# A change to a kernel

A Trainium2 kernel in raw Bass. Each change is traced through the code before it is run; then its result is given, and at the end why.

## The inputs

From the reference program:

~~~python
D_MODEL = 1024
BATCH = 1
SEQ = 256
DEPTH = 2
CTX_LEN = 256
GRID_W = 64
F_GROUPS = 4
F_GROUP_DIM = D_MODEL // 16
F_WIDTH = F_GROUPS * F_GROUP_DIM
G_HEADS = 4
G_HEAD_DIM = D_MODEL // 16
G_WIDTH = G_HEADS * G_HEAD_DIM
CHUNK = 128
A_HEADS = 8
A_NOPE = D_MODEL // 16
A_ROPE = D_MODEL // 32
A_V = D_MODEL // 16
A_QK = A_NOPE + A_ROPE
A_WIDTH = A_HEADS * A_V
Q_LORA = D_MODEL // 4
KV_LORA = D_MODEL // 8
MIX_WIDTH = F_WIDTH + G_WIDTH + A_WIDTH
IN_WIDTH = 2 * F_WIDTH + 3 * G_WIDTH + Q_LORA + KV_LORA + A_ROPE + A_WIDTH
ROPE_BASE = 10000.0
EPS = 1e-6
Q_BLOCK = 128
DEPTH_2 = 1
HEAD_DIM = 64
N_HEADS = 8
DILATED_GROUPS = ((128, 1), (512, 4), (2048, 16))
N_GROUPS = len(DILATED_GROUPS)
ATTN_WIDTH = N_HEADS * HEAD_DIM
CONV_CHANNELS = 512
CONV_WIDTH = 31
D_FF = -(-8 * D_MODEL // (3 * 256)) * 256
ROPE_THETA = 10000.0
BLOCK = 128
LN_EPS = 1e-5
QKV_COLS = N_GROUPS * 3 * ATTN_WIDTH
IN_COLS = QKV_COLS + 2 * CONV_CHANNELS + 2 * D_MODEL
def setup_inputs(seed=0):
    out = dict(first_inputs(seed))
    for name, value in second_inputs(seed + 1).items():
        if name != "x":
            out[name + "_2"] = value
    return out
def setup_inputs(seed=0):
    import zlib
    import numpy as np
    out = dict(_drawn_inputs(seed))
    spreads = {}
    factors = {'ctx': 5.461,
     'b_mod': 5.493,
     'norm_g': 7.166,
     'g_ln_g': 8.0,
     'g_bs': 8.0,
     'q_a_g': 8.0,
     'w_uq': 2.822,
     'kv_a_g': 8.0,
     'q_norm_g': 8.0,
     'k_norm_g': 8.0,
     'conv_b_2': 200.0,
     'conv_ln_g_2': 130.523,
     'conv_ln_b_2': 200.0,
     'ln1_b_2': 2.76,
     'ln2_b_2': 2.884,
     'conv_w_2': 4.691,
     'w_conv_out_2': 3.876}
    for name, (base, spread) in spreads.items():
        noise = np.random.default_rng([zlib.crc32(name.encode()), seed]).standard_normal(out[name].shape)
        drawn = base * np.exp(spread * noise) if base else spread * noise
        out[name] = __import__('jax').numpy.asarray(drawn.astype(out[name].dtype))
    for name, factor in factors.items():
        out[name] = (out[name] * factor).astype(out[name].dtype)
    return out
~~~

## The kernel

This version passes the check below. Parts that the changes do not touch are left out, as marked.

~~~python
import math
from contextlib import ExitStack
import numpy as np
import concourse.bass as bass
from concourse import mybir
F32 = mybir.dt.float32
F32R = mybir.dt.float32r
I32 = mybir.dt.int32
ALU = mybir.AluOpType
ACT = mybir.ActivationFunctionType
AX = mybir.AxisListType
P = 128
# ... lines 13 to 15 left out
KD = D // P
# ... lines 17 to 22 left out
NHL = 5
# ... lines 24 to 26 left out
def const_layout():
    items = [
        ("cvec", 8 * 2), ("bmod", 2 * 24), ("ng", 2 * 8), ("eps", 4), ("sel", 2),
        ("ones", 128), ("ident", 128),
# ... lines 31 to 50 left out
for _nm, _w in (("fin", 256), ("fgate", 256), ("gu", 256), ("gv", 256), ("ggate", 256), ("cq", 256), ("ckv", 128), ("kr", 32), ("agate", 512)):
# ... lines 52 to 58 left out
class Sig:
    def __init__(self, sem, step=1):
        self.sem, self.step, self.n, self.at, self.counting = sem, step, 0, {}, True
    def up(self, key=None):
        self.n += self.step
        if key is not None and self.counting:
            self.at[key] = self.n
        return self.sem, self.step
    def mark(self, key):
        if self.counting:
            self.at[key] = self.n
# ... lines 70 to 76 left out
    def wait_ge(self, *points):
        top = {}
        for p in points:
            if p is not None:
                top[p[0].name] = max(top.get(p[0].name, p), p, key=lambda x: x[1])
        for name, (sem, v) in top.items():
            if v > self.seen.get(name, 0):
                self.seen[name] = v
                self.e.wait_ge(sem, v)
class Psum:
    def __init__(self, ps):
# ... lines 88 to 115 stand in the diff
        b = self.bank.get(key, 0)
        return self.ps[parts, b * 512 + at:b * 512 + at + n]
class Weights:
    def __init__(self, K):
        self.K, self.plan, self.splits, self.rank, self.of, self.given, self.given_raw = K, [], [], [], {}, {}, {}
# ... lines 121 to 123 left out
    def take(self, key, desc, n, split):
        c = self.pos
        self.pos += 1
        if c == len(self.plan):
            self.plan.append((desc, n, split))
            self.rank.append(len(self.splits))
            self.of[key] = c
            if split:
                self.splits.append(c)
        return c
# ... lines 134 to 144 left out
    def ahead(self, key, n):
        c = self.of.get(key, 0)
        for j in range(min(self.rank[c] + n + 1, len(self.splits))):
            i = self.splits[j]
            if any(not self.plan[u][2] for u in range(c, i - NRAW + 1)):
                break
# ... lines 151 to 153 left out
def geometry(K):
    G = []
    for l in range(2):
# ... lines 157 to 166 left out
        g.tiles = list(range(g.x0 // P, 4))
# ... lines 168 to 170 left out
        g.ckv = area(TT)
# ... lines 172 to 174 left out
        g.cq = area(2 * N).rearrange("p (k n) -> p k n", k=2)
# ... lines 176 to 179 left out
        g.V = area(4 * 512).rearrange("p (t n) -> p t n", t=4)
# ... lines 181 to 183 left out
        g.K = area(8 * TT).rearrange("p (h n) -> p h n", h=8)
# ... lines 185 to 213 left out
FIRST = (("cq", 0), ("cq", 1), ("ckv", 0), ("fin", 0), ("fin", 1), ("fgate", 0))
def wkey(l, nm, m):
    return (l, nm, m, 1) if l == 0 and (nm, m) in FIRST else (l, nm, m)
# ... lines 217 to 219 left out
assert sum(n for _, n in PARTS) == KF
MODS0 = ((0, 4), (0, 5), (1, 2), (1, 3), (1, 0), (1, 1))
def mod_order(jobs):
    out = []
    for i, a in enumerate(jobs):
        out.append(("g", a, 0))
        if i:
            out.append(("t", jobs[i - 1], 0))
        out += [("g", a, g) for g in (1, 2, 3)]
    out.append(("t", jobs[-1], 0))
    return out
MODSTEPS0 = mod_order(MODS0)
# ... lines 232 to 242 left out
def tensor_program(K, e):
    pe, M, A, V, LO, W, ps, C = Eng(e), K.mm, K.act, K.dve, K.lo, K.W, K.ps, K.C
    hh, hl = K.hh, K.hl
    def weights(key, desc, n, split=True):
        c = W.take(key, desc, n, split)
# ... lines 248 to 252 left out
    def lin(key, wname, l, cols, kk, xh, xl, N, xw, hold=False):
        free = ps.take(key, hold=hold)
        c, wh, wl = weights(key, (wname, l, tuple(kk), cols), len(kk) * P)
        o = ps.ap(key, N)
        pe.wait_ge(*free)
# ... lines 258 to 267 left out
    def lin_first(key, wname, l, cols, n, xh, xl, N, xw):
        free = ps.take(key, hold=True)
        c, wh, wl = weights(key, (wname, l, tuple(range(KD)), cols), KD * P)
        o = ps.ap(key, N)
        pe.wait_ge(*free)
# ... lines 273 to 280 left out
        key, c, wh, wl, n = begun
# ... lines 282 to 291 left out
    def lin_many(specs, xw):
        got = []
        for key, wname, l, cols, xh, xl, N in specs:
            free = ps.take(key)
            got.append((weights(key, (wname, l, tuple(range(KD)), cols), KD * P), free))
        for k in range(KD):
            b = slice(k * P, (k + 1) * P)
            pe.wait_ge(xw(k))
            for (key, wname, l, cols, xh, xl, N), ((c, wh, wl), free) in zip(specs, got):
                o = ps.ap(key, N)
                pe.wait_ge(*free)
                e.matmul(o, wh[:, b], xh(k), start=k == 0, stop=False, skip_group_check=True)
                e.matmul(o, wh[:, b], xl(k), start=False, stop=False, skip_group_check=True)
                if k == KD - 1:
                    e.matmul(o, wl[:, b], xh(k), start=False, stop=True, skip_group_check=True).then_inc(*M.up(key))
                    W.given[c] = M.now()
                else:
                    e.matmul(o, wl[:, b], xh(k), start=False, stop=False, skip_group_check=True)
    def lin_tm(key, wname, l, cols, n, xh, xl, tiles, per, xw, side=None):
        free = []
        for t in tiles:
            free += ps.take((*key, t))
        for g in range(0, KD, per):
            kk = range(g, min(g + per, KD))
            c, wh, wl = weights((*key, "w", g // per), (wname, l, tuple(kk), cols), len(kk) * n)
            pe.wait_ge(*free)
# ... lines 318 to 334 left out
    def mod_g(l, n, g):
        key = ("mod", l, n)
        if g == 0:
            pe.wait_ge(*ps.take(key, hold=True))
        pe.wait_ge(A["c32"])
        early = l == 0 and n in EARLY
        if early:
            i = 4 * EARLY.index(n) + g
            pe.wait_ge(K.m_in[i]["in"])
            w = K.early(i)
        else:
            c, w, _ = weights((*key, g), ("w_mod", l, (2 * g, 2 * g + 1), (512 * n, 512)), 1024, split=False)
        for j in range(2):
            k = 2 * g + j
            o = ps.ap(key, 512, parts=slice(32 * (k % 3), 32 * (k % 3) + 32))
            i = e.matmul(o, K.c32[:, 32 * k:32 * k + 32], w[:, j * 512:(j + 1) * 512], start=k < 3, stop=k > 4, skip_group_check=True)
        i.then_inc(*M.up(key if g == 3 else None))
        if not early:
            W.given[c] = M.now()
        if g == 3:
            ps.drop(key)
    def mod_t(l, n):
        key = ("modT", l, n)
        pe.wait_ge(A["row", l, n], *ps.take(key))
        for j in range(4):
            i = e.transpose(ps.ap(key, 96, P * j), K.modrow[0:96, j * P:(j + 1) * P], C("ident", 0, 96, 96))
        i.then_inc(*M.up(key))
    def mod_step(what, a, g):
        if what == "g":
            mod_g(*a, g)
        else:
            mod_t(*a)
    def token_sums(key, nt):
        pe.wait_ge(V[(*key, "acc")], *ps.take((*key, "s")))
        for j in range(nt):
            i = e.matmul(ps.ap((*key, "s"), 1, j), K.acc[:, j * P:(j + 1) * P], C("ones", 0, 1), start=True, stop=True, skip_group_check=True)
        i.then_inc(*M.up((*key, "s")))
    def spread(key, n):
# ... lines 373 to 384 stand in the diff
    def first(i, a):
        nm, m = FIRST[i]
        key = (0, nm, m)
        free = ps.take(key, hold=True) if a == 0 else ()
# ... lines 389 to 391 left out
        pe.wait_ge(*free)
# ... lines 393 to 402 left out
    for i in range(3):
        first(i, 0)
    for g in range(4):
# ... lines 406 to 418 stand in the diff
        xh, xl, XH, XL = (lambda k: hh[:, k, cs]), (lambda k: hl[:, k, cs]), (lambda k: hh[:, k, :]), (lambda k: hl[:, k, :])
        ht = lambda k: V["h", l, k]
        M.mark(("go", l))
        def spec(nm, m, full=False):
            return (l, nm, m), "w_in", l, (OFF[nm] + P * m, P), XH if full else xh, XL if full else xl, TT if full else N
        def inp(nm, m, full=False):
            key, w, l_, cols, xh_, xl_, n = spec(nm, m, full)
            lin(key, w, l_, cols, range(KD), xh_, xl_, n, ht)
        if l == 0:
# ... lines 428 to 434 stand in the diff
            pe.wait_ge(*ps.take((l, "kf")))
        lin_tm((l, "gvkr"), "w_in", l, (("gvkr",), 288), 288, XH, XL, tiles, 3, ht, side=(l, "kf") if l else None)
        pe.wait_ge(*free_st, A[l, "cqsq", 1])
        for t in tiles:
            for m in range(2):
                j = (t - tiles[0]) * P
                i = e.matmul(ps.ap(st, 1, t), K.sq[:, m * 512 + j:m * 512 + j + P], C("ones", 0, 1), start=m == 0, stop=m == 1, skip_group_check=True)
        i.then_inc(*M.up((l, "cqsum")))
        pe.wait_ge(A[l, "ckvsq"])
        for t in range(4):
            i = e.matmul(ps.ap(st, 1, 4 + t), K.acc[:, t * P:(t + 1) * P], C("ones", 0, 1), start=True, stop=True, skip_group_check=True)
        i.then_inc(*M.up(st))
        ps.drop(st)
        if l == 1:
            pe.wait_ge(A[l, "kf"], *ps.take((l, "kfT")))
# ... lines 450 to 452 left out
        def kv_proj(p):
            pe.wait_ge(K.ukv_in["ukv", l], A[l, "ckv"])
            for t in (2 * p, 2 * p + 1):
                pe.wait_ge(*ps.take((l, "kn", t)))
                e.matmul(ps.ap((l, "kn", t)), g.ckv[:, t * P:(t + 1) * P], g.wkv[:, 0:512], start=True, stop=True, skip_group_check=True).then_inc(*M.up((l, "kn", t)))
                pe.wait_ge(*ps.take((l, "v", t)))
                e.matmul(ps.ap((l, "v", t)), g.ckv[:, t * P:(t + 1) * P], g.wkv[:, 512:1024], start=True, stop=True, skip_group_check=True).then_inc(*M.up((l, "v", t)))
        def q_proj(p):
            pe.wait_ge(K.uq_in["uq", l], A[l, "cq", 1])
            for t in (2 * p, 2 * p + 1):
                pe.wait_ge(*ps.take((l, "q", t), 2))
                for cc, w in ((0, 512), (512, 256)):
                    for m in range(2):
                        i = e.matmul(ps.ap((l, "q", t), w, cc), g.cq[:, m, t * P - x0:(t + 1) * P - x0], K.uq[:, m * 768 + cc:m * 768 + cc + w],
                                     start=m == 0, stop=m == 1, skip_group_check=True)
                i.then_inc(*M.up((l, "q", t)))
        def heads_T(nm, p, x, y):
            pe.wait_ge(V[l, "rope", nm, p])
            for h0 in (0, 4):
                key = (l, nm + "T", p, y, h0)
                pe.wait_ge(*ps.take(key))
# ... lines 474 to 476 left out
        def spatial():
            c, ws, _ = weights((l, "gws"), ("g_ws", l, (0, 1, 2, 3), (0, 128)), 512, split=False)
            pe.wait_ge(V[l, "gvn"])
            for m in range(2):
                pe.wait_ge(*ps.take((l, "sp", m)))
# ... lines 482 to 488 left out
        def fourier():
            c, wf, _ = weights((l, "fmix"), ("w_fmix", l, (0, 1), (0, 256)), 512, split=False)
            pe.wait_ge(K.c1["cst"])
            for i, nm in enumerate(("c64", "s64")):
                pe.wait_ge(*ps.take((l, "w12", i)))
                e.matmul(ps.ap((l, "w12", i)), C(nm), wf, start=True, stop=True, skip_group_check=True).then_inc(*M.up((l, "w12", i)))
            W.given[c] = M.now()
            if l:
                inp("fgate", 0)
            pe.wait_ge(A[l, "w12", 1], A[l, "fin", 1])
            for t in tiles:
                pe.wait_ge(*ps.take((l, "vf", t)))
# ... lines 501 to 504 left out
            inp("fgate", 1)
            for m in range(2):
                pe.wait_ge(*ps.take((l, "dft", m)))
                for s in range(2 if l == 0 else 1):
                    o = ps.ap((l, "dft", m), 256, 256 * s)
                    q = s if l == 0 else 1
                    for t in range(2):
                        tk = 2 * q + t
                        pe.wait_ge(V[l, "vf", tk])
# ... lines 514 to 522 stand in the diff
            fourier()
            for y in range(2):
                heads_T("k", 0, 0, y)
            for y in range(2):
                heads_T("q", 0, 1, y)
            kv_proj(1)
        else:
# ... lines 530 to 532 left out
            inp("ggate", 0)
            inp("gu", 0)
            inp("ggate", 1)
# ... lines 536 to 542 left out
        def scores(i):
# ... lines 544 to 546 left out
            pe.wait_ge(*K.heads_done(l, "q", t // 2, t % 2), *K.heads_done(l, "k", 0), *(K.heads_done(l, "k", 1) if t >= 2 else []), *ps.take(key))
            e.matmul(ps.ap(key, n), g.Q[0:96, t % 2, h, :], g.K[0:96, h, 0:n], start=True, stop=True, skip_group_check=True).then_inc(*M.up(key))
        def turned(i):
            nk = 2 if items[i][0] < 2 else 4
            key = (l, "pT", i)
            pe.wait_ge(V[l, "p", i], *ps.take(key))
# ... lines 553 to 556 left out
        def values(i):
# ... lines 558 to 560 left out
            if h == 0:
                pe.wait_ge(*ps.take(key, hold=True))
# ... lines 563 to 568 left out
            n.then_inc(*M.up((l, "pv", i)))
            if h == 6:
                M.mark(key)
                ps.drop(key)
# ... lines 573 to 579 stand in the diff
            if l == 0 and i == 7:
                q_proj(1)
            if l == 0 and i == 5:
                heads_T("k", 1, 0, 0)
# ... lines 584 to 589 left out
            if steps:
                mod_step(*steps.pop(0))
# ... lines 592 to 595 left out
            if i in BESIDE[l]:
                nm, m = BESIDE[l][i]
                if nm == "gws":
                    spatial()
                    M.mark(("hread", l))
                else:
                    inp(nm, m)
            if i >= ni:
                begun.append(lin_first((l, "wout", i - ni), "w_out", l, (P * (i - ni), P), 4, xh, xl, N, mt))
        for s in steps:
            mod_step(*s)
        for b in begun:
# ... lines 608 to 620 stand in the diff
    M.mark(("go", 2))
    x2h, x2l = (lambda k: hh[:, k, 0:256]), (lambda k: hl[:, k, 0:256])
    xt = lambda k: V["x2", k]
    for m in range(4):
# ... lines 625 to 627 left out
    def heads2():
        gi, w = late.pop(0)
        for t in range(2):
            key = ("tT", gi, w, t)
            pe.wait_ge(V["turn", gi, w, t], *ps.take(key))
# ... lines 633 to 646 left out
    def scores2(i):
        qb, h = ITEMS2[i]
        w = (qb + 1) * P
        pe.wait_ge(A["heads2"], *ps.take(("s2", i), 2), *ps.take(("s2", i + 1), 2))
# ... lines 651 to 655 left out
    def turned2(i):
        n = 3 * (ITEMS2[i][0] + 1)
        key = ("p2T", i)
        pe.wait_ge(V["p2", i], *ps.take(key, 2))
# ... lines 660 to 663 left out
    def values2(i):
        qb, h = ITEMS2[i]
        nb = qb + 1
        key = ("o2", qb)
        if h == 0:
            pe.wait_ge(*ps.take(key, hold=True))
# ... lines 670 to 676 left out
        if h == 6:
            M.mark(key)
            ps.drop(key)
    def conv_sums():
        pe.wait_ge(V["cn", "acc"], *ps.take(("cn", "m")))
        e.matmul(ps.ap(("cn", "m"), 256), C("ones"), K.acc[:, 0:256], start=True, stop=True, skip_group_check=True).then_inc(*M.up(("cn", "m")))
    for i in range(19):
# ... lines 684 to 687 left out
        if i == 7:
            token_sums(("cn2",), 2)
# ... lines 690 to 700 left out
    M.mark("attn2")
    for m in range(0, KD, 2):
        c, wh, wl = weights(("ao", m), ("w_attn_out_2", 0, (0, 1, 2, 3), (P * m, 2 * P)), 1024)
        for y in range(2):
            pe.wait_ge(V["o2"], *ps.take(("ao", m + y)))
# ... lines 706 to 715 left out
    def ln_sums(nm):
        pe.wait_ge(V[nm, "acc"], *ps.take((nm, "m")))
        e.matmul(ps.ap((nm, "m"), 256), C("ones"), K.acc[:, 0:256], start=True, stop=True, skip_group_check=True).then_inc(*M.up((nm, "m")))
        pe.wait_ge(*ps.take((nm, "v")))
        for k in range(KD):
            pe.wait_ge(A[nm, "sq", k])
            z = k % 4 * 256
            e.matmul(ps.ap((nm, "v"), 256), C("ones"), K.sq[:, z:z + 256], start=k == 0, stop=k == KD - 1, skip_group_check=True).then_inc(*M.up((nm, "v", k)))
    ln_sums("ln1")
    xt3 = lambda k: V["x3", k]
    for f0, nf in PARTS:
        for f in range(nf):
            m = f0 + f
            cc = (P * m, P)
            if m == 0:
                lin_many([(("up" if w == "w_ffn_up_2" else "fg", m), w, 0, cc, x2h, x2l, 256) for w in ("w_ffn_gate_2", "w_ffn_up_2")], xt3)
# ... lines 732 to 737 left out
def scalar_program(K, e):
    ac, M, A, V, HI, W, ps, C = Eng(e), K.mm, K.act, K.dve, K.hi, K.W, K.ps, K.C
    hh, hl, XT = K.hh, K.hl, K.XT
    done = [0]
    def highs(key, n=NHL - 1):
        for j, i in W.ahead(key, n):
            if j < done[0]:
                continue
            done[0] = j + 1
            ac.wait_ge(W.landed(i), W.given.get(W.splits[j - NHL]) if j >= NHL else None)
            e.activation(W.hi(i), W.raw(i), ACT.Copy).then_inc(*HI.up(j))
    def row(l, n, prev):
        ac.wait_ge(M["mod", l, n], M[("modT", *prev)] if prev else None)
        e.activation(K.modrow[0:96, :], ps.ap(("mod", l, n), 512, parts=slice(0, 96)), ACT.Copy).then_inc(*A.up(("row", l, n)))
        ps.give(("mod", l, n), A.now())
    def mod_step(what, a, g, prev):
        if what == "g":
            highs(("mod", *a, g))
            if g == 3:
                row(*a, prev)
    def square(key, src, z, n, *after):
        ac.wait_ge(*after)
        e.activation(K.sq[:, z * 512:z * 512 + n], src, ACT.Square).then_inc(*A.up(key))
    def make_h(l, k):
        for s in range(2):
# ... lines 763 to 765 left out
            e.activation(hh[:, k, c], K.sq[:, z * 256:(z + 1) * 256], ACT.Identity, bias=K.modcol(l, 0, k, s)).then_inc(*A.up(("hh", l, k, s)))
    ac.wait_ge(K.c0["cst"], V["c32z"])
    e.activation(K.c32.rearrange("p (k n) -> p k n", n=32)[:, :, 0:2], C("cvec").rearrange("p (k n) -> p k n", n=2), ACT.Silu).then_inc(*A.up("c32"))
    for k in range(KD):
        ac.wait_ge(K.x_in[k // 2]["x"])
        square(("xsq", 0, k), XT[:, k, :], k % 2, TT, V["xadd", 0, k - 2] if k >= 2 else None)
    row(0, 2, None)
# ... lines 773 to 776 left out
    def first_h(k):
        for s in range(2):
            c = slice(256 * s, 256 * s + 256)
            ac.wait_ge(V["tmp", 0, k, s], V["mod", 0, k // 4])
            e.activation(hh[:, k, c], K.htmp[:, k, c], ACT.Identity, bias=K.modcol(0, 0, k, s)).then_inc(*A.up(("hh", 0, k, s)))
    def first_highs(i, a):
        highs((0, *FIRST[i], a), 0)
    first_highs(0, 0)
    row(0, 0, (0, 2))
# ... lines 786 to 788 left out
    row(0, 3, (0, 0))
    first_highs(5, 0)
    row(0, 1, (0, 3))
# ... lines 792 to 794 left out
    def layer(l):
        g = K.G[l]
        N, cs, x0, tiles = g.N, g.cs, g.x0, g.tiles
        A.mark(("go", l))
        bar = [M["go", l], A["go", l], V["go", l]]
        def ckv_take():
            key = (l, "ckv", 0)
            ac.wait_ge(M[key], K.c1["cst"], *bar)
            e.activation(g.ckv, ps.ap(key), ACT.Copy, scale=C("kvag", l, 1)).then_inc(*A.up((l, "ckv")))
            ac.wait_ge(M["h", l, "s"])
            e.activation(K.acc[:, :], ps.ap(key), ACT.Square).then_inc(*A.up((l, "ckvsq")))
            ps.give(key, A.now())
        def silu(nm, m, dst):
            key = (l, nm, m)
            highs(wkey(*key))
# ... lines 810 to 812 left out
        def gate(nm, m, dst):
            key = (l, nm, m)
            highs(key)
            ac.wait_ge(M[key], *bar)
            e.activation(dst, ps.ap(key, N), ACT.Tanh, scale=0.5).then_inc(*A.up(key))
        def fin(m):
            key = (l, "fin", m)
            highs(wkey(*key))
            ac.wait_ge(M[key], *bar)
            e.activation(g.fi[:, m, cs], ps.ap(key, N), ACT.Copy).then_inc(*A.up(key))
            ps.give(key, A.now())
        for m in range(2):
            highs(wkey(l, "cq", m))
        highs(wkey(l, "ckv", 0))
        for m in range(2):
            key = (l, "cq", m)
            ac.wait_ge(M[key], K.c1["cst"], *bar)
            e.activation(g.cq[:, m, :], ps.ap(key, N), ACT.Copy, scale=C("qag", 2 * l + m, 1)).then_inc(*A.up(key))
            e.activation(K.sq[:, m * 512:m * 512 + N], ps.ap(key, N), ACT.Square).then_inc(*A.up((l, "cqsq", m)))
            ps.give(key, A.now())
# ... lines 833 to 841 stand in the diff
        ac.wait_ge(M[l, "gvkr"])
        if l == 1:
            e.activation(K.rs[0:32, 0:256], ps.ap((l, "kf"), 256, parts=slice(0, 32)), ACT.Copy).then_inc(*A.up((l, "kf")))
            ps.give((l, "kf"), A.now())
# ... lines 846 to 854 left out
        def kn_take(p, x, *free):
            for y in range(2):
                t = 2 * p + y
                Xy = g.X[x][:, y * 768:(y + 1) * 768].rearrange("p (h d) -> p h d", h=8)
                ac.wait_ge(M[l, "kn", t], V[l, "stat"], *free)
                e.activation(Xy[:, :, 0:64], ps.ap((l, "kn", t)).rearrange("p (h d) -> p h d", h=8), ACT.Copy, scale=g.stat[:, 4 + t:5 + t]).then_inc(*A.up((l, "kn", t)))
                ps.give((l, "kn", t), A.now())
        def q_take(p, x, *free):
            for y in range(2):
                t = 2 * p + y
                ac.wait_ge(M[l, "q", t], V[l, "stat"], *free)
# ... lines 866 to 876 left out
        def w12():
            highs((l, "fmix"))
            for i in range(2):
                key = (l, "w12", i)
                ac.wait_ge(M[key])
                e.activation(g.W12[:, i, :, :], ps.ap(key).rearrange("p (k n) -> p k n", k=2), ACT.Copy).then_inc(*A.up(key))
                ps.give(key, A.now())
# ... lines 884 to 892 stand in the diff
            squares("k", 0, 0, 0, V[l, "krb", 0])
            q_take(0, 1, M[l, "cqsum"])
            squares("q", 0, 1, 1)
# ... lines 896 to 902 left out
        else:
# ... lines 904 to 912 left out
            highs((l, "gu", 0))
# ... lines 914 to 920 left out
        def beside(nm, m):
# ... lines 922 to 925 left out
            elif nm == "gws":
                highs((l, nm))
# ... lines 928 to 932 left out
        def exps(i):
# ... lines 934 to 937 left out
            e.activation(g.Pb[:, z * 512:z * 512 + n], ps.ap((l, "s", i), n), ACT.Exp, bias=g.stat[:, 64 + z:65 + z], accum_out=g.stat[:, 68 + z:69 + z]).then_inc(*A.up((l, "exp", i)))
# ... lines 939 to 943 left out
            e.activation(g.PT[:, y * 512:y * 512 + nk * P], ps.ap((l, "pT", i), nk * P), ACT.Copy).then_inc(*A.up((l, "pt", i)))
            ps.give((l, "pT", i), A.now())
        def out(t):
# ... lines 947 to 953 stand in the diff
            if i - 1 in BESIDE[l]:
                beside(*BESIDE[l][i - 1])
            if l == 0 and i == 0:
# ... lines 957 to 969 left out
            if steps:
                s = steps.pop(0)
                mod_step(*s, prev)
                if s[0] == "g" and s[2] == 3:
                    prev = s[1]
            if 0 <= i - 2 < ni:
                pt(i - 2)
            if i in BESIDE[l] and BESIDE[l][i][0] != "gws":
                highs((l, *BESIDE[l][i]))
# ... lines 979 to 984 left out
            if i >= ni:
                highs((l, "wout", i - ni), 4 - i + ni)
        for s in steps:
            mod_step(*s, prev)
            if s[0] == "g" and s[2] == 3:
                prev = s[1]
        for m in range(KD):
            highs((l, "wout", m))
            ac.wait_ge(V[l, "res", m])
            if l == 0:
                square(("xsq", 1, m), XT[:, m, :], m % 2, TT, V["xadd", 1, m - 2] if m >= 2 else None)
            else:
# ... lines 997 to 1005 stand in the diff
    layer(1)
    g = K.G[2]
    A.mark(("go", 2))
    ac.wait_ge(M["go", 2], A["go", 2], V["go", 2])
    e.dma_start(K.cst[:, C2_TO:C2_TO + C_N - C2_FROM], K.cpack[:, C2_FROM:C_N]).then_inc(*K.c2.up("cst"))
    for m in range(4):
        highs(("cb", m))
# ... lines 1013 to 1015 left out
        highs(("ca", m))
# ... lines 1017 to 1024 left out
    for gi in range(3):
        for w in range(3):
            for q in range(4):
                highs(("qkv", gi, w, "w", q))
# ... lines 1029 to 1037 left out
    def gate(m):
        highs(("gate", m))
# ... lines 1040 to 1042 left out
    def exps2(i):
# ... lines 1044 to 1047 left out
        e.activation(pb, pb, ACT.Exp, bias=g.st2[:, z:z + 1], scale=0.125, accum_out=g.st2[:, 4 + z:5 + z]).then_inc(*A.up(("exp2", i)))
# ... lines 1049 to 1066 left out
    for i in range(19):
# ... lines 1068 to 1076 left out
        for what, m in fills(i):
            if what == "gate":
                gate(m)
            else:
                highs((what, m))
# ... lines 1082 to 1085 left out
    for m in range(KD):
        if m % 2 == 0:
            highs(("ao", m))
        ac.wait_ge(V["mgs", m], M["attn2"])
        e.activation(hh[:, m, 0:256], g.Gt[:, m, :], ACT.Copy, scale=0.5).then_inc(*A.up(("mg", m)))
    for m in range(KD):
        highs(("wo", m))
    def ln_sums(nm):
# ... lines 1094 to 1096 left out
        for k in range(KD):
            z = k % 4 * 256
            ac.wait_ge(V[nm, "c", k], M[nm, "v", k - 4] if k >= 4 else None)
            e.activation(K.sq[:, z:z + 256], XT[:, k, XC], ACT.Square).then_inc(*A.up((nm, "sq", k)))
    ln_sums("ln1")
    def x3(k):
        z = k % 4 * 256
        e.activation(XT[:, k, XC], K.sq[:, z:z + 256], ACT.Identity, bias=C("l1b", k, 1)).then_inc(*A.up(("x3", k)))
    highs(("fg", 0))
    for k in range(KD):
        z = k % 4 * 256
        ac.wait_ge(V["x3t", k])
        e.activation(hh[:, k, 0:256], K.sq[:, z:z + 256], ACT.Identity, bias=C("l1b", k, 1)).then_inc(*A.up(("x3h", k)))
# ... lines 1110 to 1112 left out
    for f0, nf in PARTS:
        for m in range(f0, f0 + nf):
            z = m % 2 * 256
            highs(("fg", m))
# ... lines 1117 to 1119 left out
            highs(("up", m))
            ac.wait_ge(V["fu", m], M["fd", f0 - PARTS[0][1] if f0 == 8 else 8, 7] if f0 else None)
            e.activation(K.fh[:, m - f0, :], K.AF[:, 512 + z:768 + z], ACT.Copy).then_inc(*A.up(("f", m)))
        for m in range(KD):
            highs(("fd", f0, m))
    ln_sums("ln2")
    for k in range(KD):
        ac.wait_ge(V["y", k])
        e.activation(XT[:, k, XC], XT[:, k, XC], ACT.Identity, bias=C("l2b", k, 1)).then_inc(*A.up(("y", k)))
def vector_program(K, e):
    dv, M, A, V, HI, LO, W, ps, C = Eng(e), K.mm, K.act, K.dve, K.hi, K.lo, K.W, K.ps, K.C
    hh, hl, XT = K.hh, K.hl, K.XT
    done = [0]
    def lows(key, n=NHL - 2):
        for j, i in W.ahead(key, n):
            if j < done[0]:
                continue
            done[0] = j + 1
            dv.wait_ge(HI[j])
            e.tensor_tensor(W.lo(i), W.raw(i), W.hi(i), ALU.subtract).then_inc(*LO.up(j))
            W.given_raw[i] = LO.now()
# ... lines 1141 to 1150 left out
    def add_up(src, first, key, *after):
        n = src.free_size()
        a = K.acc[:, 0:n]
# ... lines 1154 to 1158 left out
    def bias(l, n):
        key = ("modT", l, n)
        o = K.mod[:, l * 48 + 8 * n:l * 48 + 8 * n + 8].rearrange("p (j s) -> p j s", s=2)
        dv.wait_ge(M[key], K.c0["cst"])
        e.tensor_reduce(o, ps.ap(key).rearrange("p (j q n) -> p j n q", j=4, q=4)[:, :, 0:2, 0:3], AX.X, ALU.add).then_inc(*V.up())
        ps.give(key, V.now())
        dv.wait_ge(V.now())
        e.tensor_tensor(o, o, C("bmod", 24 * l + 4 * n, 4).unsqueeze(2).broadcast_to([P, 4, 2]), ALU.add).then_inc(*V.up(("mod", l, n)))
        if n in (2, 3):
            dv.wait_ge(V.now())
            e.scalar_tensor_tensor(out=o, in0=o, scalar=1.0, in1=C("ng", 8 * l + 4 * (n - 2), 4).unsqueeze(2).broadcast_to([P, 4, 2]), op0=ALU.add, op1=ALU.mult).then_inc(*V.up(("mod", l, n)))
# ... lines 1170 to 1178 left out
    def h_tmp(l, k):
        for s in range(2):
            c = slice(256 * s, 256 * s + 256)
            z = (2 * k + s) % 4
            dv.wait_ge(M["h", l, "b"], V["mod", l, 2 + k // 4], V["mod", l, k // 4], V["h", l, k - 2] if k >= 2 else V["h", l, "acc"])
            e.scalar_tensor_tensor(out=K.sq[:, z * 256:(z + 1) * 256], in0=XT[:, k, c], scalar=K.modcol(l, 1, k, s), in1=ps.ap(("h", l, "b"))[:, c],
# ... lines 1185 to 1187 left out
    def h_low(l, k):
        for s in range(2):
# ... lines 1190 to 1192 left out
            e.scalar_tensor_tensor(out=hl[:, k, c], in0=K.sq[:, z * 256:(z + 1) * 256], scalar=K.modcol(l, 0, k, s), in1=hh[:, k, c], op0=ALU.add, op1=ALU.subtract).then_inc(*V.up(("h", l, k)))
# ... lines 1194 to 1200 left out
    for k in range(KD):
        add_up(K.sq[:, k % 2 * 512:k % 2 * 512 + 512], k == 0, ("xadd", 0, k), A["xsq", 0, k])
    V.mark(("h", 0, "acc"))
    rstd(("h", 0), 4, D, EPS)
    bias(0, 2)
    def first_tmp(k):
        for s in range(2):
            c = slice(256 * s, 256 * s + 256)
            dv.wait_ge(A["rb"], V["mod", 0, 2 + k // 4])
# ... lines 1210 to 1215 left out
    def first_lows(i, a):
        lows((0, *FIRST[i], a), 0)
# ... lines 1218 to 1220 left out
    bias(0, 0)
# ... lines 1222 to 1224 left out
    bias(0, 3)
# ... lines 1226 to 1228 left out
    bias(0, 1)
# ... lines 1230 to 1232 left out
    def layer(l):
        g = K.G[l]
        N, cs, x0, tiles = g.N, g.cs, g.x0, g.tiles
        V.mark(("go", l))
# ... lines 1237 to 1243 stand in the diff
        dv.wait_ge(K.c1["cst"])
        tab = []
        for i, nm in enumerate(("gqr", "gkr")):
            g32 = C(nm, 32 * l, 32)
# ... lines 1248 to 1256 left out
        V.mark((l, "tab"))
        st = ps.ap((l, "st"), 8)
        t0 = tiles[0]
        dv.wait_ge(M[l, "st"])
        e.tensor_scalar(g.stat[:, t0:4], st[:, t0:4], 1.0 / 256, EPS, ALU.mult, ALU.add).then_inc(*V.up())
        e.tensor_scalar(g.stat[:, 4:8], st[:, 4:8], 1.0 / 128, EPS, ALU.mult, ALU.add).then_inc(*V.up())
# ... lines 1263 to 1271 stand in the diff
        mu, va, vu, vw = (g.stat[:, 16 * i:16 * i + n] for i in (1, 2, 4, 5))
        dv.wait_ge(A[l, "gv", 3])
        e.tensor_reduce(mu, Gv, AX.X, ALU.add).then_inc(*V.up())
        dv.wait_ge(V.now())
# ... lines 1276 to 1288 left out
        def fourier():
            if l:
                lows((l, "fgate", 0))
# ... lines 1292 to 1295 left out
            lows((l, "fgate", 1))
# ... lines 1297 to 1301 left out
        def kv_take(p, x, *free):
            for y in range(2):
                t = 2 * p + y
                Xy = g.X[x][:, y * 768:(y + 1) * 768].rearrange("p (h d) -> p h d", h=8)
                dv.wait_ge(A[l, "gv", 3], A[l, "krT"] if l else None, *free)
# ... lines 1307 to 1314 left out
        def spatial():
# ... lines 1316 to 1323 left out
            V.mark((l, "sp"))
# ... lines 1325 to 1385 left out
        else:
# ... lines 1387 to 1399 left out
            lows((l, "ggate", 0))
            hscale("k", 1, 2, 2)
            gate("ggate", 0, g.ug[:, 0, :])
            lows((l, "gu", 0))
# ... lines 1404 to 1406 left out
            lows((l, "ggate", 1))
# ... lines 1408 to 1444 left out
            e.tensor_tensor(o3, ps.ap((l, "o", t)).rearrange("p (k n) -> p k n", k=4), o3, ALU.mult).then_inc(*V.up((l, "og", t)))
            ps.give((l, "o", t), V.now())
        def out(t):
# ... lines 1448 to 1454 stand in the diff
            else:
                lows(("mod", *a, g_))
        for i in range(ni + 3):
# ... lines 1458 to 1492 left out
            if steps:
                mod_step(*steps.pop(0))
            if 0 <= i - 3 and items[i - 3][1] == 7:
                out_gate(items[i - 3][0])
            if i in BESIDE[l] and BESIDE[l][i][0] != "gws":
                lows((l, *BESIDE[l][i]))
# ... lines 1499 to 1504 left out
            if i >= ni:
                lows((l, "wout", i - ni), min(3, 4 - i + ni))
        for s in steps:
            mod_step(*s)
        for k in range(4, 8):
            V.mark((l, "mix", k))
        for m in range(KD):
            key = (l, "wout", m)
            lows(key)
            for s in range(2):
                if s == 0 and l == 1:
                    continue
                c = slice(256 * s, 256 * s + 256)
# ... lines 1518 to 1534 stand in the diff
    g = K.G[2]
    V.mark(("go", 2))
    bar = [M["go", 2], A["go", 2], V["go", 2]]
# ... lines 1538 to 1541 left out
    taps = list(TAPS)
    def conv_taps(n):
        for _ in range(min(n, len(taps))):
# ... lines 1545 to 1551 left out
    for m in range(4):
        lows(("cb", m))
        lows(("ca", m))
# ... lines 1555 to 1560 left out
        key = ("qkv", gi, w, t)
# ... lines 1562 to 1573 left out
    for gi in range(3):
        for w in range(3):
            for q in range(4):
                lows(("qkv", gi, w, "w", q))
# ... lines 1578 to 1607 left out
    def conv_out(m):
        lows(("cout", m))
# ... lines 1610 to 1612 left out
    def conv_centre():
# ... lines 1614 to 1616 left out
        for k in range(4):
            add_up(K.sq[:, k % 2 * 512:k % 2 * 512 + 256], k == 0, ("cnadd", k), A["cnsq", k], M["cn", "m"])
        V.mark(("cn2", "acc"))
# ... lines 1620 to 1630 left out
    for i in range(19):
# ... lines 1632 to 1636 left out
        if i == 4:
            assert not taps
            for k in range(4):
                add_up(g.CV[:, k, :], k == 0, ("cn", "acc"), M["h", 1, "s"])
# ... lines 1641 to 1646 left out
        for what, m in fills(i):
            if what == "cout":
                conv_out(m)
            else:
                lows((what, m))
# ... lines 1652 to 1656 left out
    for m in range(KD):
        if m % 2 == 0:
            lows(("ao", m))
# ... lines 1660 to 1667 left out
    for m in range(KD):
        lows(("wo", m))
# ... lines 1670 to 1672 left out
        add_up(XT[:, m, XC], m == 0, ("ln1", "acc"), M["cn2", "s"])
    def ln_wide(nm):
# ... lines 1675 to 1677 left out
        v, y, w = K.rs[:, 0:256], K.rs[:, 256:512], K.acc[:, 0:256]
# ... lines 1679 to 1684 left out
    def x3_low(k):
        z = k % 4 * 256
        dv.wait_ge(A["x3h", k])
        e.scalar_tensor_tensor(out=hl[:, k, 0:256], in0=K.sq[:, z:z + 256], scalar=C("l1b", k, 1), in1=hh[:, k, 0:256], op0=ALU.add, op1=ALU.subtract).then_inc(*V.up(("x3", k)))
    dv.wait_ge(V.now())
    for k in range(KD):
        z = k % 4 * 256
        dv.wait_ge(A["x3", k - 4] if k >= 4 else None, V.now())
        e.scalar_tensor_tensor(out=K.sq[:, z:z + 256], in0=XT[:, k, XC], scalar=C("l1g", k, 1), in1=r, op0=ALU.mult, op1=ALU.mult).then_inc(*V.up(("x3t", k)))
# ... lines 1694 to 1696 left out
    for f0, nf in PARTS:
        for m in range(f0, f0 + nf):
            z = m % 2 * 256
            lows(("fg", m))
            lows(("up", m))
            h = K.AF[:, 512 + z:768 + z]
            dv.wait_ge(M["up", m], A["fg", m], V["f", m - 2] if m >= 2 else None)
            e.tensor_tensor(h, K.AF[:, z:z + 256], ps.ap(("up", m), 256), ALU.mult).then_inc(*V.up(("fu", m)))
# ... lines 1705 to 1707 left out
        for m in range(KD):
            key = ("fd", f0, m)
            lows(key)
# ... lines 1711 to 1713 left out
            if f0 + nf == KF:
                add_up(XT[:, m, XC], m == 0, ("ln2", "acc"))
# ... lines 1716 to 1719 left out
def sync_program(K, e):
# ... lines 1721 to 1728 left out
    def chunks(a, b):
        nonlocal at
        for c in range(a, b):
            _, n, split = W.plan[c]
# ... lines 1733 to 1748 left out
def build(nc, cpack, xin, wpack, wmod, wuq, wukv, out):
    with ExitStack() as ctx:
        K = State()
# ... lines 1752 to 1755 left out
        K.cpack, K.xin, K.wpack, K.wmod, K.wuq, K.wukv, K.out = cpack, xin, wpack, wmod, wuq, wukv, out
        K.NAF = 22408
        K.cst = sb("cst", [P, C_SB])
        K.XT = sb("XT", [P, KD, TT])
        K.hh = sb("hh", [P, KD, TT], F32R)
        K.hl = sb("hl", [P, KD, TT], F32R)
        K.raw = sb("raw", [P, NRAW * CH])
        K.whi = sb("whi", [P, NHL * CH], F32R)
        K.wlo = sb("wlo", [P, NHL * CH], F32R)
        K.AF = sb("AF", [P, K.NAF])
        K.wk = sb("wk", [P, 1536])
        K.sq, K.rs = K.wk[:, 0:1024], K.wk[:, 1024:1536]
        K.acc = sb("acc", [P, 512])
        K.mean = K.acc[:, 256:512]
        K.mod = sb("mod", [P, 96])
        K.modrow = sb("modrow", [P, 512])
        K.nrm = sb("nrm", [P, 12])
        K.uq = sb("uq", [P, 1536])
        K.c32 = sb("c32", [P, 256])
        K.rtab = sb("rtab", [P, 256])
        pst = ctx.enter_context(nc.psum_tensor("ps", [P, 8 * 512], F32))
        K.htmp = K.AF[:, 16384:20480].rearrange("p (k n) -> p k n", k=KD)
        K.rb = K.AF[:, 20480:20992]
        K.fh, K.fl = K.hh[:, :, 256:512], K.hl[:, :, 256:512]
        K.ch, K.cl = K.hh[:, 0:4, 256:512], K.hl[:, 0:4, 256:512]
        K.oh, K.ol = K.hh[:, 4:8, 256:512], K.hl[:, 4:8, 256:512]
# ... lines 1782 to 1786 left out
        def modcol(l, what, k, s):
            c = l * 48 + 8 * (what * 2 + k // 4) + 2 * (k % 4) + s
            return K.mod[:, c:c + 1]
# ... lines 1790 to 1793 left out
        K.C, K.modcol, K.heads_done, K.early = const, modcol, heads_done, early
        K.mm, K.act, K.dve, K.hi, K.lo = sig("mm_done"), sig("act_done"), sig("dve_done"), sig("w_high"), sig("w_low")
        K.s_raw = [sig(f"raw_in{i}", 16) for i in range(NRAW)]
        K.x_in = [sig(f"x_in{i}", 16) for i in range(4)]
        K.m_in = [sig(f"mod_in{i}", 16) for i in range(16)]
        K.c0, K.c1, K.c2, K.uq_in, K.ukv_in, K.s_out = (sig(n, 16) for n in ("c0_in", "c1_in", "c2_in", "uq_in", "ukv_in", "out_done"))
        sigs = [K.mm, K.act, K.dve, K.hi, K.lo, *K.s_raw, *K.x_in, *K.m_in, K.c0, K.c1, K.c2, K.uq_in, K.ukv_in, K.s_out]
        K.ps, K.W = Psum(pst), Weights(K)
        K.G = geometry(K)
# ... lines 1803 to 1805 left out
        assert sum(P * n for _, n, _ in plan) == WTOTAL, sum(n for _, n, _ in plan)
# ... lines 1807 to 1812 left out
        def _(e):
            tensor_program(K, e)
        @block.sync
        def _(e):
            sync_program(K, e)
        @block.scalar
        def _(e):
            scalar_program(K, e)
        @block.vector
        def _(e):
            vector_program(K, e)
    return plan
def tables():
# ... lines 1826 to 1833 left out
    for nm, m in (("c64", np.cos(b)), ("s64", np.sin(b))):
# ... lines 1835 to 1838 left out
    c["ones"] = np.ones((128, 128), f32)
# ... lines 1840 to 1842 left out
    row = np.repeat(np.arange(4, dtype=f32), 64)
    col = np.tile(np.arange(64, dtype=f32), 4)
    ar, ac = (row[:, None] * inv[None]).astype(f32), (col[:, None] * inv[None]).astype(f32)
# ... lines 1846 to 1867 left out
def kernel(**inputs):
# ... lines 1869 to 1891 left out
    for nm, src in (("gq", "q_norm_g"), ("gk", "k_norm_g")):
        z = np.ones((P, 2), f32)
# ... lines 1894 to 1904 left out
    for nm, (off, n) in C_AT.items():
# ... lines 1906 to 1911 left out
    for (name, l, ks, cc), n, _ in plan:
# ... lines 1913 to 1931 left out
~~~

## The check

Each version is built for the chip and then run in the instruction-level simulator with its race detector on. The run must end, and the outputs must be finite and agree with the reference within bounds. A version can fail by a data race, a semaphore race, a deadlock, NaN or inf, wrong values, a read of memory that it has not written, or a refusal by the build. The simulator fills memory that was never written with NaN and refuses most reads of bytes that still belong to an earlier tile. The race detector takes semaphore waits and drains, with what follows from them, as order. Queue order serves between TensorE's matmuls and transposes, except in the row-tile case below; on another engine it does not order a compute instruction's write after an earlier compute instruction's read, whatever the distance. It also counts as data races, when nothing orders them, two engines on one PSUM bank and 32-partition quadrant, reads included; two matmuls from different row tiles of one tiling mode into one bank and quadrant; and two Pool instructions in which different Q7 cores both read or both write the same 16 partitions, the cores being counted from each operand's start partition. A wait on an engine's compute instruction covers its earlier compute instructions. Most reads of SBUF or PSUM bytes last written under another tensor's name are refused, padding included.

## Change 1, to the kernel above

~~~diff
--- before.py
+++ after.py
@@ -88,28 +88,27 @@
         self.ps, self.bank, self.freed = ps, {}, {}
         self.begin()
     def begin(self):
-        self.i, self.holder, self.held = 0, [None] * 8, set()
+        self.clock, self.holder, self.held, self.age = 0, [None] * 8, set(), [0] * 8
     def take(self, key, n=1, hold=False):
-        for _ in range(16):
-            i = self.i % 8
-            if i + n <= 8 and not any(j in self.held for j in range(i, i + n)):
-                break
-            self.i += 1
-        else:
+        free = [i for i in range(9 - n) if not any(j in self.held for j in range(i, i + n))]
+        if not free:
             raise RuntimeError("no PSUM bank is free")
-        self.i = i + n
+        i = min(free, key=lambda i: (max(self.age[i:i + n]), i))
+        self.clock += 1
         self.bank[key] = i
         out = []
         for j in range(i, i + n):
             if self.holder[j] is not None:
                 out += self.freed.get(self.holder[j], [])
-            self.holder[j] = key
+            self.holder[j], self.age[j] = key, self.clock
             if hold:
                 self.held.add(j)
         return out
     def drop(self, key, n=1):
+        self.clock += 1
         for j in range(self.bank[key], self.bank[key] + n):
             self.held.discard(j)
+            self.age[j] = self.clock
     def give(self, key, *points):
         self.freed[key] = points
     def ap(self, key, n=512, at=0, parts=slice(0, P)):
@@ -373,12 +372,14 @@
         pe.wait_ge(V[(*key, "dg")], *ps.take((*key, "b"), hold=True))
         e.matmul(ps.ap((*key, "b"), n), C("ones"), K.rs[:, 0:n], start=True, stop=True, skip_group_check=True).then_inc(*M.up((*key, "b")))
     pe.wait_ge(K.c0["cst"])
-    for g in range(4):
-        mod_g(0, 2, g)
+    mod_g(0, 2, 0)
+    mod_g(0, 2, 1)
     token_sums(("h", 0), 4)
-    mod_t(0, 2)
+    mod_g(0, 2, 2)
+    mod_g(0, 2, 3)
     spread(("h", 0), TT)
     ps.drop(("h", 0, "b"))
+    mod_t(0, 2)
     for g in range(4):
         mod_g(0, 0, g)
     mod_t(0, 0)
@@ -406,13 +407,11 @@
         mod_g(0, 3, g)
     first(3, 0)
     mod_t(0, 3)
+    for g in range(4):
+        mod_g(0, 1, g)
     first(4, 0)
-    mod_g(0, 1, 0)
-    mod_g(0, 1, 1)
+    mod_t(0, 1)
     first(5, 0)
-    mod_g(0, 1, 2)
-    mod_g(0, 1, 3)
-    mod_t(0, 1)
     def layer(l):
         g = K.G[l]
         N, cs, x0, tiles = g.N, g.cs, g.x0, g.tiles
@@ -428,7 +427,7 @@
             for i in range(len(FIRST)):
                 first(i, 1)
         else:
-            lin_many([spec("cq", 0), spec("cq", 1), spec("ckv", 0, True)], ht)
+            lin_many([spec("cq", 0), spec("cq", 1), spec("ckv", 0, True), spec("fin", 0), spec("fin", 1)], ht)
         st = (l, "st")
         free_st = ps.take(st, hold=True)
         if l == 1:
@@ -514,9 +513,6 @@
                         e.matmul(o, g.Vf[:, tk, m * P:(m + 1) * P], C("c256", 256 * t, 256), start=t == 0, stop=False, skip_group_check=True)
                         i = e.matmul(o, g.Vf[:, tk, 256 + m * P:256 + (m + 1) * P], C("s256", 256 * t, 256), start=False, stop=t == 1, skip_group_check=True)
                 i.then_inc(*M.up((l, "dft", m)))
-        if l:
-            inp("fin", 0)
-            inp("fin", 1)
         kv_proj(0)
         if l == 0:
             q_proj(0)
@@ -573,7 +569,7 @@
         ni = len(items)
         begun = []
         mt = lambda k: V[l, "mix", k]
-        steps = list(MODSTEPS0) if l == 0 else mod_order(((1, 5),))
+        steps = list(MODSTEPS0) if l == 0 else mod_order(((1, 4), (1, 5)))
         for i in range(ni + 3):
             if i < ni:
                 scores(i)
@@ -608,13 +604,17 @@
             lin_rest(b, xh, xl, N, mt)
         for m in range(len(begun), KD):
             lin((l, "wout", m), "w_out", l, (P * m, P), range(KD), xh, xl, N, mt)
+        if l == 0:
+            key = ("h", 1, "s")
+            pe.wait_ge(V["h", 1, "acc"], *ps.take(key))
+            for j in range(4):
+                e.matmul(ps.ap(key, 1, j), K.acc[:, j * P:(j + 1) * P], C("ones", 0, 1), start=j == 0, stop=False, skip_group_check=True).then_inc(*M.up("acc1"))
+            pe.wait_ge(A["xsq", 1, KD - 1])
+            for j in range(4):
+                i = e.matmul(ps.ap(key, 1, j), K.sq[:, 512 + j * P:512 + (j + 1) * P], C("ones", 0, 1), start=False, stop=j == 3, skip_group_check=True)
+            i.then_inc(*M.up(key))
     layer(0)
-    token_sums(("h", 1), 4)
-    for g in range(3):
-        mod_g(1, 4, g)
     spread(("h", 1), TT)
-    mod_g(1, 4, 3)
-    mod_t(1, 4)
     ps.drop(("h", 1, "b"))
     layer(1)
     g = K.G[2]
@@ -833,9 +833,9 @@
         ckv_take()
         e.dma_start(K.uq[:, :], K.wuq[l]).then_inc(*K.uq_in.up(("uq", l)))
         e.dma_start(g.wkv, K.wukv[l]).then_inc(*K.ukv_in.up(("ukv", l)))
+        fin(0)
+        fin(1)
         if l == 0:
-            fin(0)
-            fin(1)
             silu("fgate", 0, g.fg[:, 0, :])
         for i in range(3):
             highs((l, "gvkr", "w", i))
@@ -884,9 +884,6 @@
         def gv_squares():
             ac.wait_ge(V[l, "gvc"])
             e.activation(g.gsq[:, 0:256 * len(tiles)], g.gv[:, tiles[0] * 256:1024], ACT.Square).then_inc(*A.up((l, "gvsq")))
-        if l:
-            fin(0)
-            fin(1)
         kn_take(0, 0)
         gv_squares()
         if l == 0:
@@ -947,7 +944,7 @@
             ac.wait_ge(V[l, "og", t], M["hread", l])
             e.activation(hh[:, 4:8, t * P:(t + 1) * P], g.ag[:, :, t * P - x0:(t + 1) * P - x0], ACT.Copy, scale=0.5).then_inc(*A.up((l, "oh", t)))
         ni = len(items)
-        steps, prev = (list(MODSTEPS0), (0, 1)) if l == 0 else (mod_order(((1, 5),)), (1, 4))
+        steps, prev = (list(MODSTEPS0), (0, 1)) if l == 0 else (mod_order(((1, 4), (1, 5))), (1, 1))
         for i in range(ni + 3):
             if i < ni:
                 exps(i)
@@ -997,9 +994,6 @@
                 ac.wait_ge(M["hread", l])
                 e.activation(hh[:, m, 0:256], XT[:, m, 256:512], ACT.Copy).then_inc(*A.up(("x2h", m)))
     layer(0)
-    for g in range(4):
-        highs(("mod", 1, 4, g))
-    row(1, 4, (1, 1))
     ac.wait_ge(M[0, "wout", 7])
     for k in range(KD):
         make_h(1, k)
@@ -1237,7 +1231,7 @@
         bar = [M["go", l], A["go", l], V["go", l]]
         def gate_in(nm, m):
             lows((l, nm, m))
-        for nm, m in FIRST if l == 0 else FIRST[:3]:
+        for nm, m in FIRST if l == 0 else FIRST[:5]:
             lows(wkey(l, nm, m))
         for i in range(3):
             lows((l, "gvkr", "w", i))
@@ -1263,9 +1257,6 @@
         ps.give((l, "st"), V.now())
         rsqrt(g.stat[:, t0:8], g.stat[:, 120 + t0:128], g.stat[:, 128 + t0:136])
         V.mark((l, "stat"))
-        if l:
-            lows((l, "fin", 0))
-            lows((l, "fin", 1))
         n = 4 * len(tiles)
         Gv = g.gv[:, t0 * 256:1024].rearrange("p (g d) -> p g d", d=64)
         G2 = g.gsq[:, 0:1024 - t0 * 256].rearrange("p (g d) -> p g d", d=64)
@@ -1448,7 +1439,7 @@
             dv.wait_ge(A[l, "oh", t], V[l, "og", t])
             e.scalar_tensor_tensor(out=hl[:, 4:8, t * P:(t + 1) * P], in0=g.ag[:, :, t * P - x0:(t + 1) * P - x0], scalar=0.5, in1=hh[:, 4:8, t * P:(t + 1) * P], op0=ALU.mult, op1=ALU.subtract).then_inc(*V.up((l, "ol", t)))
         ni = len(items)
-        steps = list(MODSTEPS0) if l == 0 else mod_order(((1, 5),))
+        steps = list(MODSTEPS0) if l == 0 else mod_order(((1, 4), (1, 5)))
         def mod_step(what, a, g_):
             if what == "t":
                 bias(*a)
@@ -1518,17 +1509,14 @@
                 dv.wait_ge(M[key], V["mod", l, 4 + m // 4])
                 e.scalar_tensor_tensor(out=XT[:, m, c], in0=ps.ap(key)[:, 256 * s - x0:256 * s - x0 + 256], scalar=K.modcol(l, 2, m, s), in1=XT[:, m, c], op0=ALU.mult, op1=ALU.add).then_inc(*V.up((l, "res", m)))
             ps.give(key, V.now())
-            if l == 0:
+            if l == 0 and m < KD - 1:
                 add_up(K.sq[:, m % 2 * 512:m % 2 * 512 + 512], m == 0, ("xadd", 1, m), A["xsq", 1, m])
-            else:
+                V.mark(("h", 1, "acc"))
+            if l == 1:
                 dv.wait_ge(A["x2h", m], M["hread", l])
                 e.tensor_tensor(hl[:, m, 0:256], XT[:, m, 256:512], hh[:, m, 0:256], ALU.subtract).then_inc(*V.up(("x2", m)))
     layer(0)
-    V.mark(("h", 1, "acc"))
     rstd(("h", 1), 4, D, EPS)
-    for g in range(4):
-        lows(("mod", 1, 4, g))
-    bias(1, 4)
     dv.wait_ge(M[0, "wout", 7])
     make_h(1, range(KD))
     layer(1)
~~~

### Trace

1. The diff, in order.
 - Psum: the round-robin pointer becomes least-recently-taken, with `age` and `clock`. Every bank number may move.
 - Tensor prologue: `token_sums(("h", 0), 4)` goes between the `mod_g(0, 2, …)` calls, and `mod_t(0, 2)` goes after `spread`.
 - Tensor prologue: all `mod_g(0, 1, g)` come before `first(4, 0)`, and `mod_t(0, 1)` before `first(5, 0)`.
 - Layer 1: `fin` 0 and 1 join `lin_many`; the scalar `fin` calls and vector `lows` move to match.
 - Job (1,4) moves from between the layers into layer 1's `steps`.
 - Layer 1's norm sum: the k=7 square is no longer added by VectorE; TensorE adds it from `K.sq[:, 512:1024]` into bank ("h",1,"s").

2. Allocator. `free` lists starts 0..8-n with no held bank, and the key is `max(self.age[i:i+n])`. First trips: ages all 0, so banks 0, 1, 2 are given. `take` still returns `self.freed.get(self.holder[j], [])` for every bank of the span, so each reuse carries the old holder's release. Could a bank be reused sooner than before? The oldest unheld bank is chosen, and `drop` refreshes the age, so a just-dropped bank comes last. The freed points follow the holder, not the bank number, so a moved bank loses no wait.

3. Held banks in the prologue. After `first(0..2, 0)` 3 are held; `mod(0,3)` makes 4, then drops. `first(3,0)` gives 4, `mod(0,1)` 5 and drops, `first(4,0)` 5, `mod_t(0,1)` uses one of 3, `first(5,0)` 6. The old order reached 7 with `mod(0,1)` held. No exhaustion here.

4. Does the prologue order close a cycle? `spread` needs V "dg", from `rstd`, which VectorE issues before `bias(0, 2)`; so `mod_t(0, 2)` after `spread` is not needed earlier. ScalarE's `row(0, 2, None)` needs M["mod",0,2], now issued before `spread`. For `mod_t(0, 1)`: it waits A["row",0,1], which ScalarE issues after `first_highs(5, 0)`. That is split j=5, waiting on `W.given` of split 0, the matmuls of `first(0, 0)`, already issued. `row(0, 1, (0, 3))` needs modT(0,3), also earlier on TensorE. `first(5, 0)` is needed by neither printed line. Some scalar and vector lines there are left out; the printed ones form no cycle.

5. `lin_many` with five specs against NHL = 5. Let cq0, cq1, ckv, fin0, fin1 be r..r+4, and wout7 be r-1. All five high and low slots must be live together, which is exactly 5. HI for r+4 waits given[r-1], that is wout7, already issued in layer 0. HI for r+5 (gvkr 0) waits given[r], raised at k=7 of `lin_many`.
 - ScalarE: `highs(cq0)`, n=4, covers r..r+4. `highs(cq1)` reaches r+5 and blocks until k=7.
 - VectorE: `lows(cq0)`, n=3, covers r..r+3; `lows(cq1)` reaches r+4, whose HI is already issued. Only then does `lows(ckv)` ask for r+5.
 So TensorE has all five lows and reaches k=7, which releases ScalarE. A sixth spec would have locked; five do not.

6. Later `lows`. `lows(fin0)` and `lows(fin1)` ask up to r+7. HI[r+6] comes in `highs(ckv)`; HI[r+7] comes in `highs(fin0)`, after the cq copies and `ckv_take`. Those wait M of `lin_many`, K.c1 and M["h",1,"s"], none behind VectorE's lows. The old `lows` of fin vanish from after the statistics, and their splits now come earlier in the plan, consistent on all three engines. `W.ahead` keeps its break against non-split chunks.

7. Banks in layer 1: five of `lin_many`, then `st`, `kf` and two for gvkr make nine, so one is reused. The oldest of the five is cq0's at worst, whose `ps.give(key, A.now())` follows ScalarE's copy. That copy needs no gvkr matmul. The wait is satisfiable.

8. Moved `fin` writes `g.fi[:, m, cs]`. It carries `*bar`, so layer 0 users are finished. Whether its area overlaps a short-lived layer 1 buffer lies in omitted geometry lines; layer 0 already writes it at this same point through the same function.

9. New sum. VectorE adds m=0..6; `V.mark(("h", 1, "acc"))` is overwritten each trip and ends at xadd 6. TensorE waits it, then reads K.acc. Then it waits A["xsq",1,7], which is written at z = 7 % 2 = 1, columns 512..1023, exactly the columns `512 + j * P`. Both tiles are full 128 rows.
 Bits: j=0 has start, clearing the bank's bits; columns 1..3 find clear bits and overwrite, as the Trainium skill's PSUM page states for matmuls without first_mm. The second group adds at all four columns. A start on j=1 would be harmless, its absence too. Value = seven squares plus the eighth: complete.

10. What went with the removed `add_up` at m=7: VectorE's wait on A["xsq",1,7], and the acc mark covering res 7. `h_tmp(1, 0)` overwrites K.sq, and the later call `h_tmp(1, 7)` reads XT[:,7]. `h_tmp(1, 0)` waits M["h",1,"b"], which follows V dg, M["h",1,"s"], A["xsq",1,7] and V[0,"res",7]. So the K.sq reads of TensorE, the write of ScalarE and the XT write are all ordered. The last vector read of K.sq is xadd 6, under the acc mark. K.acc's next printed writer, `ckv_take`, waits M["h",1,"s"]. `M.up(key)` uses the name that `rstd` and `cn` expect.

11. Job (1,4) in layer 1. `mod_order` gives 10 steps over ni+3 = 19 trips (16 items). Trips 0,1,2,3 carry g0, g1, g2, g3 of (1,4); trip 4 is g0 of (1,5), trip 5 the transpose of (1,4). Correction: `mod_order` starts (1,5) with g0 then t, so trips 4 and 5 stand thus, and g1..g3 are 6..8, t at 9. ScalarE starts with prev (1,1), the last job of MODS0, and moves to (1,4) after g3, so `row(1, 5)` waits modT(1,4) before rewriting modrow. Uses are at `V["mod", l, 4 + m // 4]` after the loop. Begun holds start at trip 16, after all steps. The host and `WTOTAL` follow the plan with the same chunks.

12. Weighing. No certain fault appears. The riskiest new access is TensorE's read of K.sq 512..1023 against ScalarE's write and `h_tmp`'s overwrite, closed by `pe.wait_ge(A["xsq", 1, KD - 1])` and M["h",1,"b"]. Next is the five-wide `lin_many`, closed by the NHL-1 and NHL-2 look-ahead. What remains is the omitted geometry and prologue lines. The forecast is that the version passes.

Verdict before the run: it passes the check (chance of passing: 82 in 100).

### Result

The version passed the check.

## Why change 1 passed

A near version deadlocked:

~~~text
DeadlockException: Deadlock detected!
simulate(): machine quiescent with 33 timeline(s) still parked — deadlock:
  core 0 I-10241: parked on SemWait { wait: SyncWait { sync_type: semaphore, id: 96, ant_name: Some("barrier_Pool_Activation_PE_DVE_SP_gather"), wait_mode: sem_ge_imm, wait_value: Some(4), wait_reg: None }, receive_overhead_ns: 8 }
  core 0 I-1413: parked on SemWait { wait: SyncWait { sync_type: semaphore, id: 102, ant_name: Some("dve_done"), wait_mode: sem_ge_imm, wait_value: Some(348), wait_reg: None }, receive_overhead_ns: 29 }
[cut]
~~~

From that version to this one:

~~~diff
--- before.py
+++ after.py
@@ -1513,5 +1513,5 @@
                 add_up(K.sq[:, m % 2 * 512:m % 2 * 512 + 512], m == 0, ("xadd", 1, m), A["xsq", 1, m])
                 V.mark(("h", 1, "acc"))
-            else:
+            if l == 1:
                 dv.wait_ge(A["x2h", m], M["hread", l])
                 e.tensor_tensor(hl[:, m, 0:256], XT[:, m, 256:512], hh[:, m, 0:256], ALU.subtract).then_inc(*V.up(("x2", m)))
~~~

The easiest break was VectorE's residual loop. The change narrows its first branch to `if l == 0 and m < KD - 1:`, so layer 0's last trip, m = 7, no longer enters it. `if l == 1:` keeps that trip out of the second branch.

With the near version's `else:`, l = 0 and m = 7 falls in and meets `dv.wait_ge(A["x2h", m], M["hread", l])`. The only printed `A.up(("x2h", m))` stands in ScalarE's non-zero-layer branch, after `ac.wait_ge(V[l, "res", m])` for l = 1. VectorE must finish layer 0 to raise that, so the two wait for ever.

The message fits: an instruction is parked on `dve_done` reaching 348, a count that a stopped VectorE likely never gives. The message does not name VectorE's own wait.

The missing eighth square is supplied by TensorE: it waits `A["xsq", 1, KD - 1]` and adds `K.sq[:, 512 + j * P:512 + (j + 1) * P]` in the same bank. `start=j == 0` clears the bank's bits once, so all four columns keep their first sums. The bit rule is the Trainium skill's PSUM page; the deadlock rule comes from the code's in-order waits.

On a chip. No chip run of this version is shown, and a pass in the simulator leaves that open.

The trace in hindsight. The forecast was right. Steps 5, 9 and 10 carried it, closing the five-wide `lin_many` and the split norm sum. No step ran layer 0's m = 7 through the new `if l == 1:`, the branch where the near version hung.

Step 9 is false in "A start on j=1 would be harmless": a start at j = 1 clears the whole bank's bits, column 0 included, so the second group's j = 0 matmul would overwrite column 0's seven-square sum.

Step 8 rested on left-out geometry, step 4 partly on left-out prologue lines. The pass settles both for the simulator.

To carry over. When a condition with an `else` is narrowed, run the trip that now leaves the first branch, and check that every wait in the branch it would enter can be met at that point. When a sum is split between engines, also check which matmul starts the bank.
